# A change to a kernel

A Trainium2 kernel in Tile. Each change is traced through the code before it is run; then its result is given, and at the end why.

## The inputs

From the reference program:

~~~python
D_MODEL = 1024
BATCH = 1
SEQ = 1024
DEPTH = 1
PLE_DIM = 256
HEAD_DIM = 64
FOX_HEADS = 8
SB_HEADS = 8
FOX_WIDTH = FOX_HEADS * HEAD_DIM
SB_WIDTH = SB_HEADS * HEAD_DIM
D_FF = 2816
Q_BLOCK = 128
EPS = 1e-6
FORGET_BIAS_INIT = 2.0
IN_SIZES = (FOX_WIDTH, FOX_WIDTH, FOX_WIDTH, FOX_HEADS, SB_WIDTH, SB_WIDTH, SB_WIDTH, D_MODEL, D_MODEL)
IN_WIDTH = 3 * FOX_WIDTH + FOX_HEADS + 3 * SB_WIDTH + 2 * D_MODEL
kernel_name = "hybrid_fox_stickbreak_macaron_ple"
_drawn_inputs = setup_inputs
def setup_inputs(seed: int = 0) -> dict:
    key = jax.random.key(seed)
    ks = jax.random.split(key, 24)
    def w(k, shape, fan_in):
        return jax.random.normal(k, shape, jnp.float32) * (fan_in ** -0.5)
    def gain(k, shape):
        return 1.0 + 0.05 * jax.random.normal(k, shape, jnp.float32)
    L = DEPTH
    return {
        "x": jax.random.normal(ks[0], (BATCH, SEQ, D_MODEL), jnp.float32),
        "p": jax.random.normal(ks[1], (DEPTH, BATCH, SEQ, PLE_DIM), jnp.float32),
        "ffn1_norm": gain(ks[2], (L, D_MODEL)),
        "ffn1_w_gate": w(ks[3], (L, D_MODEL, D_FF), D_MODEL),
        "ffn1_w_up": w(ks[4], (L, D_MODEL, D_FF), D_MODEL),
        "ffn1_w_down": w(ks[5], (L, D_FF, D_MODEL), D_FF),
        "mix_norm": gain(ks[6], (L, D_MODEL)),
        "w_in": w(ks[7], (L, D_MODEL, IN_WIDTH), D_MODEL),
        "forget_bias": FORGET_BIAS_INIT + 0.1 * jax.random.normal(ks[8], (L, FOX_HEADS), jnp.float32),
        "q_norm": gain(ks[9], (L, HEAD_DIM)),
        "k_norm": gain(ks[10], (L, HEAD_DIM)),
        "w_branch_fox": w(ks[11], (L, FOX_WIDTH, D_MODEL), FOX_WIDTH),
        "w_branch_sb": w(ks[12], (L, SB_WIDTH, D_MODEL), SB_WIDTH),
        "w_out": w(ks[13], (L, D_MODEL, D_MODEL), D_MODEL),
        "ffn2_norm": gain(ks[14], (L, D_MODEL)),
        "ffn2_w_gate": w(ks[15], (L, D_MODEL, D_FF), D_MODEL),
        "ffn2_w_up": w(ks[16], (L, D_MODEL, D_FF), D_MODEL),
        "ffn2_w_down": w(ks[17], (L, D_FF, D_MODEL), D_FF),
        "ple_norm": gain(ks[18], (L, D_MODEL)),
        "w_ple_gate": w(ks[19], (L, D_MODEL, D_MODEL), D_MODEL),
        "w_ple_proj": w(ks[20], (L, PLE_DIM, D_MODEL), PLE_DIM),
    }
def setup_inputs(seed=0):
    import zlib
    import numpy as np
    out = dict(_drawn_inputs(seed))
    spreads = {}
    factors = {'ffn1_norm': 2.688,
     'forget_bias': 33.536,
     'q_norm': 7.221,
     'k_norm': 7.121,
     'ffn2_norm': 3.37,
     'ple_norm': 56.208}
    for name, (base, spread) in spreads.items():
        noise = np.random.default_rng([zlib.crc32(name.encode()), seed]).standard_normal(out[name].shape)
        drawn = base * np.exp(spread * noise) if base else spread * noise
        out[name] = __import__('jax').numpy.asarray(drawn.astype(out[name].dtype))
    for name, factor in factors.items():
        out[name] = (out[name] * factor).astype(out[name].dtype)
    return out
~~~

## The kernel

This version passes the check below. Parts that the changes do not touch are left out, as marked.

~~~python
from contextlib import ExitStack
from itertools import chain as seq, islice
import types
import concourse.bass as bass
import concourse.tile as tile
from concourse import mybir
from concourse._compat import with_exitstack
from concourse.masks import make_identity
F32 = mybir.dt.float32
F32R = mybir.dt.float32r
BF16 = mybir.dt.bfloat16
AF = mybir.ActivationFunctionType
# ... lines 13 to 15 left out
P = 128
S = 1024
D = 1024
FF = 2816
KD = D // P
NT = S // P
NF = FF // 256
HD = 64
NH = 8
EPS = 1e-6
# ... lines 26 to 37 left out
):
    nc = tc.nc
    cp = ctx.enter_context(tc.tile_pool(name="const", bufs=1))
    st = ctx.enter_context(tc.tile_pool(name="stats", bufs=4))
    sb = ctx.enter_context(tc.tile_pool(name="sb", bufs=2))
    pp = ctx.enter_context(tc.tile_pool(name="pp", bufs=2, space=bass.MemoryType.PSUM))
    dp = ctx.enter_context(tc.tile_pool(name="dram", bufs=1, space=bass.MemoryType.DRAM))
# ... lines 45 to 48 left out
    def slot(tag, shape, dt=F32):
        pad = -shape[-1] % 16
        t = sb.tile([*shape[:-1], shape[-1] + pad], dt, tag=tag, bufs=BUFS[tag], name=nm(tag))
        return t[:, :, :shape[-1]] if pad else t
    def stat(shape, tag, bufs=4):
        return st.tile(shape, F32, tag=tag, bufs=bufs, name=nm(tag))
    ring = [0, 0, 0]
    def bank(tag):
        return pp.tile([P, 512], F32, tag=tag, bufs=PSUM[tag], name=nm("ps"))
# ... lines 58 to 63 left out
    last = {}
    manual = [False]
    def pe(ins):
        order("pe", ins)
# ... lines 68 to 71 left out
        last[key] = ins
    def f(ap):
        return ap.bitcast(F32)
    def run(steps):
        for _ in steps:
            pass
    def weave(steps, side):
        done = 0
        for _ in steps:
# ... lines 81 to 84 left out
    def split(hi, lo, src, eng_hi, eng_lo, ordered=False):
# ... lines 86 to 92 left out
    def wraw_load(pieces, nk, n, tag="RAW"):
        raw = slot(tag, [P, nk, n])
        c = 0
        for src in pieces:
# ... lines 97 to 100 left out
    def wsplit(raw, nk, n, tags=("WH", "WL"), eng_lo=nc.gpsimd):
# ... lines 102 to 107 left out
    def wlow(raw, hi, nk, n, tag, eng_lo=nc.gpsimd):
# ... lines 109 to 130 left out
    ones1 = cp.tile([P, 1], F32, name="ones1")
    nc.vector.memset(ones1[:], 1.0)
    gains = cp.tile([P, 4, KD], F32, name="gains")
    for i, gain in enumerate((ffn1_norm, mix_norm, ffn2_norm, ple_norm)):
        nc.scalar.dma_start(gains[:, i, :], gain[0])
    xd = dp.tile([KD, P, S], F32, name="x_mid")
    pd = dp.tile([KD, P, S], F32, name="p_proj")
    yd = dp.tile([8, 2, P, S], F32, name="y_pairs")
# ... lines 139 to 192 stand in the diff
    def load_res(X, src, half, b):
        nc.sync.dma_start(X[half][:, 4 * b:4 * b + 4, :], src[4 * b:4 * b + 4, :, half * 512:half * 512 + 512].rearrange("k p n -> p k n"))
# ... lines 195 to 227 stand in the diff
            norm_sq(N[0], t)
# ... lines 229 to 276 stand in the diff
        eng.tensor_add(s12[:, 0, :], g1[:, 1, :], g2[:, 1, :])
        eng.tensor_sub(s12[:, 1, :], s12[:, 0, :], g1[:, 0, :])
        eng.tensor_sub(s34[:, 0, :], g1[:, 0, :], g1[:, 1, :])
        eng.tensor_sub(s34[:, 1, :], g2[:, 0, :], s12[:, 1, :])
# ... lines 281 to 283 left out
    def make_down(wdown, hid, chunks, scale, sum_tags):
        D_ = {}
        OP = {}
        A_ = {}
# ... lines 288 to 312 left out
        def load_hid(c, i, held=None):
            raw = A_[c, i] = []
# ... lines 315 to 330 left out
        def prep(c, i):
            wt = D_[c, *((0, 0), (1, 0), ("t2",), ("t1",), (1, 1), (0, 1), (1, 0))[i]]
            for which, src in ((1, wt), (0, A_.pop((c, i), ()))):
                k = 0
                for s in src:
                    k = operand(c, i, which, k, s)
            if c + 1 < len(chunks):
                if i == 3:
                    wd_block(c + 1, 0, 0, ("WH", "WH"))
                    wd_block(c + 1, 1, 0, (("RAW", "RAW"), ("WL", "WL"))[(c + 1) % 2])
                elif i == 5:
                    wd_block(c + 1, 0, 1, ("T", "T"))
                    wd_block(c + 1, 1, 1, ("T", "T"))
            if c and i < 2 or i in (3, 4):
                wd_sums(c, (1, 2, None, 3, 4)[i])
        def product(c, i, X):
            g = 0 if i in (0, 2, 5, 6) else 1
            fresh = i in (0, 1, 3)
            if fresh:
                groups[g] = [bank(t) for t in (("sc", "sc", "sc", "av"), ("pt", "pf", "pt", "pf"))[g]]
            act, wt = OP.pop((c, i))
            nk = chunks[c][1] - chunks[c][0]
            half, d = PR[i][2]
            def matmuls(t):
                n = 0
                for a, b in ((0, 0), (0, 1), (1, 0)):
                    for k in range(nk):
                        pe(nc.tensor.matmul(groups[g][t][:], wt[:, b, k, t * P:(t + 1) * P], act[:, a, k, :], start=(fresh and n == 0), stop=(i in (6, 1, 4) and n == 3 * nk - 1), skip_group_check=True))
                        n += 1
            def evict(t):
                xs = X[half][:, d * 4 + t, :]
                if scale == 1.0:
                    nc.vector.tensor_add(xs, groups[g][t][:], xs)
                else:
                    nc.vector.scalar_tensor_tensor(xs, groups[g][t][:], scale, xs, ALU.mult, ALU.add)
# ... lines 366 to 372 stand in the diff
        return seqn + [(n, 1), (n - 1, 4), (n, 2), (n, 6), (n, 5), (n, 7), (n - 1, 3), (n, 3), (n, 4)]
    def make_up(N, src, nm_, tags, first_fn, first_done=None, over=None):
        B = {}
        W, hls, E = {}, {}, {}
        turns = {"hl": 0}
        def load(n):
            W[n] = {"r": [slot(t, [P, 4, 256]) for t in tags["raw"].get(n, (("WH", "WH"), ("KH", "KL"))[n % 2])]}
            for kh in range(2):
                nc.sync.dma_start(W[n]["r"][kh][:], src(n)[:, 4 * kh:4 * kh + 4, :])
        def part(n, m):
            r = W[n]["r"]
            one, two = slice(0, P), slice(P, 256)
            if m in (6, 7):
                return W[n]["s"][:, 7 - m]
# ... lines 387 to 407 stand in the diff
            W[n]["s"] = slot(tags["sum"].get(n, "RAW"), [P, 2, 4, P])
            a11, a21, a22, s3, s2 = part(n, 1), part(n, 5), part(n, 4), part(n, 7), part(n, 6)
            eng.tensor_sub(s3, a11, a21)
            eng.tensor_add(a21, a21, a22)
            eng.tensor_sub(s2, a21, a11)
        def last_sum(n, eng=nc.gpsimd):
            eng.tensor_sub(part(n, 2), part(n, 2), part(n, 6))
        def prep(n, m, eng=nc.vector):
            if m == (2 if n == 3 else 1) and n > 2:
# ... lines 417 to 423 stand in the diff
                last_sum(n)
            if m == 3:
                if n + 2 < nm_:
                    load(n + 2)
# ... lines 428 to 510 stand in the diff
                for q in range(4):
                    combo_s(q, 7)
# ... lines 513 to 523 stand in the diff
        LA = 4
        nm_ = 2 * NF
        seqn = up_order(nm_)
        U = make_up(N, lambda n: wsrc[n % 2][:, :, n // 2 * 256:n // 2 * 256 + 256], nm_, tags, AF.Silu)
        E = U.E
        def evict(n, m, ps):
            up, j = n % 2, n // 2
            if m == 1:
                E[n] = [slot(t, [P, 2, 512]) for t in (("GF", "RN"), ("Y", "Y"))[up]]
            e1, e2 = E[n]
# ... lines 534 to 567 left out
        with tc.manual_schedule():
            U.evict = evict
            entry(U)
            for s, (n, m) in enumerate(seqn):
# ... lines 572 to 575 left out
                if n % 2 and m == (4 if n == 1 else 3) and n < nm_ - 1:
                    hidden_sums(n, ("PT", "PT"))
                if s + LA < len(seqn):
                    if seqn[s + LA] == (nm_ - 2, 3):
                        down.wd_block(0, 0, 0, ("WH", "WH"))
                        down.load_hid(0, 0)
                if (n, m) == (nm_ - 1, 7):
                    down.wd_block(0, 1, 0, ("RAW", "RAW"))
                    down.load_hid(0, 1)
                    down.prep(0, 0)
                elif (n, m) == (nm_ - 1, 3):
# ... lines 587 to 596 stand in the diff
                if s and s + 2 < len(steps):
                    down.load_hid(*steps[s + 2])
                if s != 1 and s + 1 < len(steps):
                    down.prep(*steps[s + 1])
                matmuls, evict_down = down.product(c, i, X)
# ... lines 602 to 613 left out
                final = c == len(down.chunks) - 1
# ... lines 615 to 623 left out
    def wload_nat(w, cols, tags=(("WH", "WL"), ("WH", "WL")), eng_lo=nc.gpsimd):
# ... lines 625 to 628 left out
    hT = []
# ... lines 630 to 663 left out
    def v_units(col, extra, cell, new_bank=fill_bank):
        n = 256 + extra
        add_load(cell, lambda: mix_nat([(col, col + n)], NAT))
        def unit(t):
# ... lines 668 to 673 left out
            src = ps[:, :256].rearrange("p (h d) -> p h d", h=4)
# ... lines 675 to 678 left out
    def fox_qk_units(pair, cell, tags=NAT, sq_tag="PT", new_bank=fill_bank):
        add_load(cell, lambda: mix_nat([(FQ + pair * P, FQ + pair * P + P), (FK + pair * P, FK + pair * P + P)], tags))
        def unit(t):
# ... lines 682 to 689 left out
            src = ps[:, :256].rearrange("p (s h d) -> p s h d", s=2, h=2)
# ... lines 691 to 703 left out
    def fill_stacks(stacks, ps, cs, gain=None):
        Q, KH, KL = stacks
# ... lines 706 to 712 left out
        for dst, src in ((Q[a, cs], KH[a, cs]), (Q[b, cs], KL[a, cs]), (KH[a, cs], KH[b, cs]), (KL[a, cs], KL[b, cs])):
# ... lines 714 to 751 left out
    def p_units(d, pT, new_bank):
        cell = {}
        add_load(cell, lambda: wload([kp(w_ple_proj[0])[:, :, d * 512:d * 512 + 512]], 2, 512))
        def fetch():
            weights(cell, 1)
            for k in range(2):
                pT[k] = slot("RAW", [P, S])
                nc.sync.dma_start(pT[k][:], p[0, 0, k * P:(k + 1) * P, :])
            return
            yield
# ... lines 762 to 785 left out
    def forget_logs(wk):
# ... lines 787 to 791 left out
        e, d, s, s2, acc = (wk[:, i, :] for i in range(5))
        nc.scalar.activation(e, y, AF.Abs)
        nc.scalar.activation(e, e, AF.Exp, scale=-1.0)
# ... lines 795 to 814 left out
        ps = [bank("sc"), bank("sc")]
# ... lines 816 to 828 left out
    def pop(upto=None):
        n = 1 + (len(pend) > 5)
        while pend and (n if upto is None else pend[0][:2] <= upto):
            pend.pop(0)[2]()
            n -= 1
# ... lines 834 to 837 left out
    def scores(step, fill):
        step["pr"] = []
        Q, KH, KL = step["st"]["st"]
        fox = step["fox"]
        def row(i):
# ... lines 843 to 845 left out
            T = slot("T", [P, S])
# ... lines 847 to 900 left out
    def apply(step, fill):
# ... lines 902 to 904 left out
        av = bank("av")
        pts = {}
        def transposes(kpair):
# ... lines 908 to 915 left out
            pt = slot("PT", [P, 2, 512], F32R)
            high = nc.scalar.copy(pt[:, 0, :width], ps[:, :width])
# ... lines 918 to 920 left out
            def low():
                ins = nc.vector.tensor_sub(pt[:, 1, :width], ps[:, :width], f(pt[:, 0, :width]))
                if not step["fox"]:
                    order("dve", ins)
            return low
        def values(kpair):
            pt = pts[kpair]
# ... lines 928 to 939 left out
        def turn_and_scan(kpair):
            low = transposes(kpair)
# ... lines 942 to 959 left out
        Y = step["y"]
# ... lines 961 to 963 left out
        def add():
# ... lines 965 to 981 left out
    def mix_start():
# ... lines 983 to 987 left out
        pieces = [[kp(win)[:, 4 * kh:4 * kh + 4, a:a + n] for a, n in cols] for cols in (((FV + 256, 256 + NH),), ((FQ + q0, P), (FK + q0, P))) for kh in range(2)]
        raws = {}
        N, Xs = [], []
        def gate_out(n, i, e):
            nc.sync.dma_start(gd[2 * n + i].rearrange("p (h n) -> p h n", h=2), e[:])
        def load_qk(i):
            if i == 0:
                raws["qk"] = [wraw_load(pieces[2 + kh], 4, 256, ("KH", "KL")[kh]) for kh in range(2)]
# ... lines 996 to 1003 stand in the diff
            if m == 1:
                E[n] = [slot(t, [P, 2, 512]) for t in ("GF", "RN")]
            e1, e2 = E[n]
            if m == 1:
                nc.scalar.copy(e1[:, 0, :], ps[:])
            elif m == 6:
                nc.scalar.copy(e1[:, 1, :], ps[:])
            elif m == 7:
                nc.scalar.copy(e2[:, 1, :], ps[:])
                nc.vector.tensor_add(e2[:, 1, :], e2[:, 1, :], F.bank_of[n, "d"][:])
                nc.scalar.activation(e2[:, 1, :], e2[:, 1, :], AF.Sigmoid)
            elif m == 2:
                nc.vector.tensor_add(e1[:, 0, :], e1[:, 0, :], ps[:])
            elif m == 3:
                nc.vector.tensor_add(e1[:, 1, :], e1[:, 1, :], ps[:])
                nc.scalar.activation(e1[:], e1[:], AF.Sigmoid)
                gate_out(n, 0, e1)
            elif m == 4:
                nc.scalar.activation(e2[:, 0, :], ps[:], AF.Sigmoid)
                gate_out(n, 1, e2)
        F.evict = evict
# ... lines 1025 to 1031 stand in the diff
            L = len(seqn)
            for s, (n, m) in enumerate(seqn):
                evict(n, m, F.product(n, m))
                F.begin(s)
                if s + 4 < L:
                    F.prep(*seqn[s + 4])
                if s == L - 16:
                    raws["v"] = [wraw_load(pieces[kh], 4, 256 + NH, "PT") for kh in range(2)]
                elif s == L - 5:
                    mx["v"]["w"] = [wsplit(raws["v"][kh], 4, 256 + NH, ("T", "WL")) for kh in range(2)]
                elif s == L - 2:
                    mx["qk"]["w"] = [wsplit(raws["qk"][kh], 4, 256, tags[kh]) for kh in range(2)]
# ... lines 1044 to 1050 stand in the diff
    def attention():
        fox_pairs = FOX_PAIRS
        vf1, vf0, vs0, vs1 = mx["v"], {}, {}, {}
        qk = [mx["qk"]] + [{} for _ in range(3)]
        stacks = [{} for _ in range(16)]
# ... lines 1056 to 1076 left out
        wk = slot("KL", [P, 6, NT * NH])
        sums = forget_logs(wk)
# ... lines 1079 to 1156 left out
        for half in range(2):
# ... lines 1158 to 1181 left out
    def fox_branch_units():
        cells = [{} for _ in range(5)]
        for m in range(5):
            add_load(cells[m], lambda m=m: wload([kp(w_branch_fox[0])[:, :, m * P:(m + 1) * P]], 4, P))
        def unit(m, half):
            if half == 0:
                A.append(slot(("Q", "KH", "KL", "Y", "GF")[m], [P, S]))
            a = A[m]
            ps = bank("pf")
# ... lines 1191 to 1251 stand in the diff
    nc.sync.dma_start(gqk[HD:P, :], k_norm[0].unsqueeze(1))
    nc.vector.tensor_scalar(gqk[0:HD, :], gqk[0:HD, :], HD ** -0.5, None, ALU.mult)
    attention()
    od = dp.tile([4, P, 7, 512], F32, name="branch_sums")
    xm = dp.tile([KD, P, S], F32, name="x_mix")
    xe = dp.tile([KD, P, S], F32, name="x_end")
    for m in range(5, KD):
        w = wload([kp(w_branch_fox[0])[:, :, m * P:(m + 1) * P]], 4, P)
        A.append(slot(("RN", "Q", "KH")[m - 5], [P, S]))
        for half in range(2):
            ps = bank(("sc", "sc", "sc", "pf", "pt", "pf")[2 * (m - 5) + half])
# ... lines 1263 to 1269 stand in the diff
        nc.sync.dma_start(gs[m][:], gd[KD + m].rearrange("p (h n) -> p h n", h=2))
        if KD + m in raw_gates:
            nc.scalar.activation(gs[m][:], gs[m][:], AF.Sigmoid)
    load_gate(0)
    w = wload([kp(w_branch_sb[0])[:, :, 0:P]], 4, P)
    for m in range(KD):
        nw = None
        if m + 1 < KD:
# ... lines 1278 to 1284 stand in the diff
            oproj.prep(0, 0)
        elif m == 7:
            oproj.wd_block(0, 1, 0, ("RAW", "RAW"))
        g = gs[m]
        for half in range(2):
# ... lines 1290 to 1299 left out
    N = []
    def second_entry(F):
# ... lines 1302 to 1308 left out
        for i in range(7):
            if 0 < i < 5:
                oproj.load_hid(0, i + 2)
            if 1 < i < 6:
                oproj.prep(0, i + 1)
            matmuls, evict = oproj.product(0, i, Xm)
            if i == 0:
                for t in range(4):
                    matmuls(t)
                oproj.wd_sums(0, 1)
                oproj.wd_sums(0, 2)
                oproj.prep(0, 2)
# ... lines 1321 to 1327 stand in the diff
                up_step(N, Xm, xm, F, i, t)
        up_first(N, F)
# ... lines 1330 to 1356 stand in the diff
            if m == 1:
                nc.scalar.copy(e1[:, 0, :], ps[:])
            elif m == 6:
                nc.scalar.copy(e1[:, 1, :], ps[:])
            elif m == 7:
                nc.scalar.copy(e2[:, 1, :], ps[:])
# ... lines 1363 to 1403 stand in the diff
        "forget_bias", "q_norm", "k_norm", "w_branch_fox", "w_branch_sb", "w_out", "ffn2_norm",
        "ffn2_w_gate", "ffn2_w_up", "ffn2_w_down", "ple_norm", "w_ple_gate", "w_ple_proj"]
_OUTS = [((1, 1024, 1024), "float32")]
def kernel(**inputs):
# ... lines 1408 to 1414 left out
    for name in _INS:
# ... lines 1416 to 1418 left out
        elif name in ("ffn1_norm", "mix_norm", "ffn2_norm", "ple_norm"):
# ... lines 1420 to 1422 left out
        args.append(nc.dram_tensor(f"in_{name}_dram", a.shape, _mybir.dt.from_np(a.dtype), kind="ExternalInput").ap())
    for i, (shape, dtype) in enumerate(_OUTS):
        dt = _mybir.dt.from_np(_np.dtype(dtype))
        args.append(nc.dram_tensor(f"out_{i}_dram", shape, dt, kind="ExternalOutput").ap())
# ... lines 1427 to 1431 left out
~~~

## The check

Each version is built for the chip and then run in the instruction-level simulator with its race detector on. The run must end, and the outputs must be finite and agree with the reference within bounds. A version can fail by a data race, a semaphore race, a deadlock, NaN or inf, wrong values, a read of memory that it has not written, or a refusal by the build. The simulator fills memory that was never written with NaN and refuses most reads of bytes that still belong to an earlier tile. Tile gives a tile its slot at its first write; tiles of one tag take their slots in the order in which the code first writes them, while other ready work may be reordered; a deadlock over slots is found when the kernel is built.

## Change 1, to the kernel above

~~~diff
--- before.py
+++ after.py
@@ -139,54 +139,56 @@
     gd = dp.tile([16, P, S], F32, name="gates")
     fd = dp.tile([NH, S], F32, name="forget_sums")
     ad = [dp.tile([NF, P, 7, 512], F32, name=f"hidden_{i}") for i in range(2)]
-    def norm_begin(X, i, tags):
-        return {"x": X, "g": gains[:, i, :], "tags": tags, "s": {}}
-    def norm_at(N, k):
-        if "w" in N:
-            i, j = k % 4, k // 4
-            if i not in N["w"]:
-                N["w"][i] = slot(N["tags"][i], [P, 2, 512])
-            return N["w"][i][:, j, :]
-        i, j = divmod(k, 2)
-        if i not in N["s"]:
-            N["s"][i] = slot(N["tags"][i], [P, 2, 512])
-        return N["s"][i][:, j, :]
-    def norm_sq(N, k, eng=nc.gpsimd):
-        d = norm_at(N, k)
+    def scratch():
+        return {"t": [slot("PT", [P, 2, 512]) for _ in range(2)], "n": 0}
+    def norm_begin(X, i, half, q, tags=("Q", "Q", "KH", "KH")):
+        return {"x": X, "g": gains[:, i, :], "half": half, "q": q, "tags": tags, "w": {}}
+    def norm_sq(N, k, eng=nc.gpsimd, ps=None):
+        q = N["q"]
+        if ps is None and "acc" not in N:
+            d = N["acc"] = q["t"][0][:, N["half"], :]
+            nc.scalar.activation(d, N["x"][:, k, :], AF.Square, scale=D ** -0.5)
+            return
+        q["n"] += 1
+        d = q["t"][1][:, q["n"] % 2, :]
         nc.scalar.activation(d, N["x"][:, k, :], AF.Square, scale=D ** -0.5)
-        if "acc" in N:
+        if ps is None:
             eng.tensor_add(N["acc"], N["acc"], d)
-        else:
-            N["acc"] = d
+            return
+        for t in range(4):
+            pe(nc.tensor.matmul(ps[:, t:t + 1], d[:, t * P:(t + 1) * P], ones1[:], start=(k == 0 and t == 0), stop=(k == KD - 1), skip_group_check=True))
     def norm_sum(N, ps):
         acc = N.pop("acc")
         for t in range(4):
             pe(nc.tensor.matmul(ps[:, t:t + 1], acc[:, t * P:(t + 1) * P], ones1[:], start=True, stop=True))
+        norm_pow(N, ps)
+    def norm_pow(N, ps):
         rs = N["r"] = stat([P, 4], "rs")
-        nc.vector.tensor_scalar(rs[:], ps[:, 0:4], EPS, None, ALU.add)
+        nc.scalar.activation(rs[:], ps[:, 0:4], AF.Copy, bias=EPS)
         nc.gpsimd.tensor_tensor(rs[:], rs[:], mhalf[:, 0:4], ALU.pow)
     def norm_row(N, ps):
         rs = N.pop("r")
         for t in range(4):
             pe(nc.tensor.transpose(ps[:, t * P:(t + 1) * P], rs[:, t:t + 1].broadcast_to([P, P]), identf[:]))
         N["row"] = ps
+    def norm_at(N, k):
+        if N["half"] == 0:
+            return N["x"][:, k, :]
+        i, j = k % 4, k // 4
+        if i not in N["w"]:
+            N["w"][i] = slot(N["tags"][i], [P, 2, 512])
+        return N["w"][i][:, j, :]
     def norm_mul(N, k):
         nc.vector.scalar_tensor_tensor(norm_at(N, k), N["x"][:, k, :], N["g"][:, k:k + 1], N["row"][:], ALU.mult, ALU.mult)
     def norm_high(N, k):
         if "B" not in N:
             N["B"] = [slot("H", [P, 2, 4, 512], F32R) for _ in range(2)]
-        nc.scalar.copy(N["B"][k // 4][:, 0, k % 4, :], norm_at(N, k))
+        nc.scalar.copy(N["B"][k // 4][:, 0, k % 4, :], N["x"][:, k, :])
     def norm_low(N, k, eng=nc.vector):
         B = N["B"][k // 4]
-        eng.tensor_sub(B[:, 1, k % 4, :], norm_at(N, k), f(B[:, 0, k % 4, :]))
-    zero = []
-    def busy(src=None):
-        if src is None:
-            zero.append(slot("T", [P, P]))
-            nc.vector.memset(zero[0][:], 0.0)
-            zero.append(bank("av"))
-            return
-        pe(nc.tensor.matmul(zero[1][:], zero[0][:], src, start=True, stop=True))
+        eng.tensor_sub(B[:, 1, k % 4, :], N["x"][:, k, :], f(B[:, 0, k % 4, :]))
+    def claim(t):
+        nc.vector.memset(t[:, 0, 0:1], 0.0)
     def finished(X, dst, half, k):
         if k % 2:
             nc.sync.dma_start(dst[k - 1:k + 1, :, half * 512:half * 512 + 512].rearrange("k p n -> p k n"), X[half][:, k - 1:k + 1, :])
@@ -195,33 +197,34 @@
     def products(F):
         ps = F.product(1, 1)
         F.evict(1, 1, ps)
-        F.sums(1, nc.vector)
-        F.b(3)
         ps = F.product(1, 2)
-        F.prep(1, 5)
+        F.t(0)
+        F.t(1)
+        F.l(0)
+        F.evict(1, 2, ps)
         F.prep(2, 1)
-        F.evict(1, 2, ps)
-        for k in range(4):
-            F.t(k)
-            if k:
-                F.l(k - 1)
-                F.u(k - 1, nc.gpsimd)
+        F.t(2)
+        F.l(1)
+        F.t(3)
+        F.l(2)
         F.l(3)
-        F.u(3, nc.gpsimd)
+        F.prep(2, 2)
         F.plain(0, 1)
         for k in range(4):
-            F.v(k)
-            F.s(k, 6)
-        F.prep(2, 2)
+            F.u(k)
+            if k:
+                F.s(k - 1, 6)
         F.plain(1, 1)
+        F.s(3, 6)
         F.prep(1, 6)
-    def up_begin(N, X, gi, F, i, tags):
+    def up_begin(N, X, gi, F, i):
         if not N:
-            N.append(norm_begin(X[0], gi, tags[0]))
-            N.append(norm_begin(X[1], gi, tags[1]))
-            N[1]["w"] = {}
-        if i == 6:
+            q = scratch()
+            N.extend(norm_begin(X[half], gi, half, q) for half in range(2))
+        if i == 4:
             F.load(0)
+        elif i == 5:
+            F.load(1)
     def up_step(N, X, dst, F, i, t):
         if i == 1:
             finished(X, dst, 0, t)
@@ -229,48 +232,56 @@
         elif i == 4:
             finished(X, dst, 0, 4 + t)
             norm_sq(N[0], 4 + t, nc.vector if t == 3 else nc.gpsimd)
+            if t == 3:
+                F.prep(0, 1)
+                F.prep(0, 2)
         elif i == 5:
             if t == 0:
                 norm_sum(N[0], bank("pt"))
-            elif t == 1:
+            elif t == 2:
                 norm_row(N[0], bank("pf"))
-            for k in ((), (0, 1), (2, 3, 4), (5, 6, 7))[t]:
+            for k in ((), (), (0, 1, 2, 3), (4, 5, 6))[t]:
                 norm_mul(N[0], k)
             finished(X, dst, 1, 4 + t)
             norm_sq(N[1], 4 + t)
         elif i == 6:
             finished(X, dst, 1, t)
-            if t == 2:
-                F.prep(0, 1)
-            for k in ((0, 1), (2, 3, 4), (5, 6), (7,))[t]:
+            if t == 0:
+                norm_mul(N[0], 7)
+            for k in ((0, 1, 2), (3, 4), (5, 6), (7,))[t]:
                 norm_high(N[0], k)
             norm_sq(N[1], t, nc.vector if t == 3 else nc.gpsimd)
-            for k in ((0, 1), (2, 3, 4), (5, 6), (7,))[t]:
-                norm_low(N[0], k, nc.gpsimd if k in (4, 5) else nc.vector)
+            for k in ((0, 1, 2), (3, 4), (5, 6), (7,))[t]:
+                norm_low(N[0], k)
     def up_first(N, F):
-        F.load(1)
-        F.prep(0, 2)
+        F.load(2)
         F.plain(0, 0, (0,))
         norm_sum(N[1], bank("sc"))
         F.prep(0, 5)
-        F.prep(0, 4, nc.gpsimd)
+        F.prep(0, 4)
+        F.prep(1, 1)
+        F.prep(1, 2)
+        F.sums(1, nc.vector)
         F.plain(0, 0, (1,))
         norm_row(N[1], bank("av"))
+        F.prep(1, 5)
+        F.plain(1, 0)
+        combos(F)
+        products(F)
+    def combos(F):
         F.a(0)
-        F.plain(1, 0, (0,))
+        F.b(0, nc.gpsimd)
         F.a(1)
-        F.b(0)
-        F.prep(1, 1)
-        F.load(2)
-        F.plain(1, 0, (1,))
+        F.b(1, nc.gpsimd)
         F.a(2)
-        F.b(1)
-        F.prep(1, 2)
+        F.b(2, nc.gpsimd)
         F.a(3)
-        F.b(2)
-        products(F)
-    HOMES = {"12": "X", 3: ("T",) * 4, 5: "H", 6: "H", 7: "X", 4: "X"}
-    UP_TAGS = {"raw": {0: ("RAW", "RAW"), 1: ("WH", "WH"), 2: ("RAW", "RAW"), 3: ("WH", "WH"), 4: ("KH", "KL")}, "sum": {1: "WH", 2: "KL", 3: "KL"}, "w": ("Q", "Q", "KH", "KH"), "hl": ("WL", "WL", "WL", "KL") + ("PT",) * 4 + ("WL", "WL", "WL", "PT"), "B": HOMES}
+        for k in range(3):
+            F.b(k)
+        F.b(3, nc.vector)
+        F.b(3)
+    HOMES = {"12": ("T",) * 4, 3: "H", 5: "X", 6: "H", 7: ("T",) * 4, 4: "X"}
+    UP_TAGS = {"raw": {0: ("GF", "RN"), 1: ("WH", "WH"), 2: ("RAW", "RAW"), 3: ("WH", "WH"), 4: ("KH", "KL")}, "sum": {1: "WH", 2: "KL", 3: "KL"}, "hl": ("WL", "WL", "WL", "KL") + ("PT",) * 4 + ("WL", "WL", "WL", "PT"), "B": HOMES}
     PR = ((0, 0, (0, 0)), (1, 1, (0, 0)), (4, 2, (0, 1)), (3, 3, (1, 1)), (6, 4, (0, 1)), (5, 5, (1, 1)), (2, 6, (1, 0)))
     def block_sums(out, g1, g2, tags, eng=nc.gpsimd):
         s12, s34 = (slot(t, [P, 2, 512]) for t in tags)
@@ -366,7 +377,7 @@
             return matmuls, evict
         return types.SimpleNamespace(wd_block=wd_block, wd_sums=wd_sums, load_hid=load_hid, operand=operand, prep=prep, product=product, chunks=chunks)
     def up_order(nm_):
-        seqn = [(1, 5), (2, 1), (1, 6), (2, 2), (1, 7), (2, 6), (2, 5), (1, 3), (2, 7), (1, 4)]
+        seqn = [(2, 1), (1, 5), (2, 2), (1, 6), (1, 7), (2, 6), (2, 5), (1, 3), (2, 7), (1, 4)]
         for n in range(3, nm_ - 1):
             seqn += [(n, 1), (n - 1, 4), (n, 2), (n - 1, 3), (n, 6), (n, 5), (n, 7)]
         n = nm_ - 1
@@ -387,21 +398,21 @@
             return {1: r[0][:, :, one], 5: r[0][:, :, two], 2: r[1][:, :, one], 3: r[1][:, :, one], 4: r[1][:, :, two]}[m]
         def plain(f_, half, parts=(0, 1), out=True):
             if parts[0] == 0:
-                bank_of["plain"] = bank(("pt", "pf")[f_])
-            ps = bank_of["plain"]
+                bank_of["plain", f_] = bank(("pt", "pf")[f_])
+            ps = bank_of["plain", f_]
             i = 12 * parts[0]
             for kh in parts:
-                hl, rb = hls[0, ((1, 2), (5, 4))[f_][kh]], B[("12", 3)[kh]] if half else N[0]["B"][kh]
+                hl, rb = hls[0, ((1, 2), (5, 4))[f_][kh]], B[("12", 3)[kh]] if half else whole(N[0]["B"][kh])
                 for a, b in ((0, 0), (1, 0), (0, 1)):
                     for k in range(4):
-                        pe(nc.tensor.matmul(ps[:], hl[:, a, k, :], right(rb, b, k), start=(i == 0), stop=(i == 23)))
+                        pe(nc.tensor.matmul(ps[:], hl[:, a, k, :], rb[b](k), start=(i == 0), stop=(i == 23)))
                         i += 1
             if i == 24 and out:
                 silu(f_, half)
         def silu(f_, half):
             if 0 not in E:
                 E[0] = [slot(t, [P, 2, 512]) for t in ("GF", "RN")]
-            nc.scalar.activation(E[0][f_][:, half, :], bank_of.pop("plain")[:], first_fn)
+            nc.scalar.activation(E[0][f_][:, half, :], bank_of.pop(("plain", f_))[:], first_fn)
             if first_done is not None and half:
                 first_done(0, f_, E[0][f_])
         def sums(n, eng=nc.gpsimd):
@@ -417,7 +428,7 @@
                 sums(n, nc.vector if n == 3 else nc.gpsimd)
             k = turns["hl"]
             turns["hl"] += 1
-            tag = tags["hl"][k] if k < len(tags["hl"]) else ("WL", "WL", "WL", "Q", "Q", "PT")[k % 6]
+            tag = tags["hl"][k] if k < len(tags["hl"]) else tags.get("cycle", ("WL", "WL", "WL", "Q", "Q", "PT"))[k % 6]
             hl = hls[n, m] = slot(tag, [P, 2, 4, P], F32R)
             split(hl[:, 0], hl[:, 1], part(n, m), nc.scalar, eng)
             if m == 2 and n > 2:
@@ -428,83 +439,77 @@
                 elif over is not None:
                     over(n + 2 - nm_)
         bank_of = {}
-        def product(n, m):
+        def product(n, m, cols=slice(0, 512)):
             key = (n, {1: "b", 6: "b", 7: "b", 4: "b", 2: "a", 5: "d", 3: "d"}[m])
             if m in (1, 2, 5):
                 bank_of[key] = bank({"b": "sc", "a": "pt", "d": "pf"}[key[1]])
             ps = bank_of[key]
             first, final = m in (1, 2, 5), m in (4, 2, 3)
-            hl = hls.pop((n, m))
+            hl = hls[n, m]
+            if cols.stop == 512:
+                del hls[n, m]
             i = 0
             for a, b in ((0, 0), (0, 1), (1, 0)):
                 for k in range(4):
-                    pe(nc.tensor.matmul(ps[:], hl[:, a, k, :], rhs(m, b, k), start=(first and i == 0), stop=(final and i == 11), skip_group_check=True))
+                    pe(nc.tensor.matmul(ps[:, cols], hl[:, a, k, :], B[m][b](k)[:, cols], start=(first and i == 0), stop=(final and i == 11), skip_group_check=True))
                     i += 1
             return ps
-        def rhs(m, b, k):
-            return right(B[m], b, k)
+        def whole(t):
+            return lambda k: t[:, 0, k, :], lambda k: t[:, 1, k, :]
         def home(m):
             tag = tags["B"][m]
             if isinstance(tag, str):
-                return slot(tag, [P, 2, 4, 512], F32R)
-            return [slot(t, [P, 2, 512], F32R) for t in tag]
-        def right(t, b, k):
-            if isinstance(t, list):
-                return t[2 * b + k // 2][:, k % 2, :]
-            return t[:, b, k, :]
+                return whole(slot(tag, [P, 2, 4, 512], F32R))
+            t = [slot(x_, [P, 2, 512], F32R) for x_ in tag]
+            return lambda k: t[k // 2][:, k % 2, :], lambda k: t[2 + k // 2][:, k % 2, :]
+        def xk(half, k):
+            return norm_at(N[half], k)
         def high(m, k, src):
-            nc.scalar.copy(right(B[m], 0, k), src)
+            nc.scalar.copy(B[m][0](k), src)
         def low(m, k, src, eng=nc.vector):
-            eng.tensor_sub(right(B[m], 1, k), src, f(right(B[m], 0, k)))
-        t1s = {}
-        def t1(k):
-            if "t1" in tags:
-                if not t1s:
-                    t1s[0] = slot(tags["t1"], [P, 4, 512])
-                return t1s[0][:, k, :]
-            if k // 2 not in t1s:
-                t1s[k // 2] = slot(("RN", "GF")[k // 2], [P, 2, 512])
-            return t1s[k // 2][:, k % 2, :]
-        def wk(k, i):
-            return N[1]["w"][k][:, i, :]
+            eng.tensor_sub(B[m][1](k), src, f(B[m][0](k)))
         def combo_a(k):
             if k == 0:
-                B[1], B[2] = N[0]["B"]
+                B[1], B[2] = (whole(t) for t in N[0]["B"])
                 B[3] = home(3)
                 B["12"] = home("12")
             norm_mul(N[1], k)
             norm_mul(N[1], k + 4)
-            high("12", k, wk(k, 0))
-            high(3, k, wk(k, 1))
-        def combo_b(k):
-            low("12", k, wk(k, 0))
-            low(3, k, wk(k, 1), nc.gpsimd)
+            high("12", k, xk(1, k))
+            high(3, k, xk(1, k + 4))
+        def combo_b(k, eng=None):
+            if eng is not None:
+                low("12", k, xk(1, k), eng)
+            else:
+                low(3, k, xk(1, k + 4))
         def combo_t(k):
             if k == 0:
                 B[5] = home(5)
-            d = t1(k)
-            nc.vector.tensor_sub(d, wk(k, 0), f(right(B[1], 0, k)))
-            nc.vector.tensor_sub(d, d, f(right(B[1], 1, k)))
-            high(5, k, d)
+            nc.vector.tensor_sub(xk(0, k), xk(1, k), xk(0, k))
+            high(5, k, xk(0, k))
         def combo_l(k):
-            low(5, k, t1(k))
-        def combo_u(k, eng=nc.vector):
-            eng.tensor_sub(wk(k, 0), wk(k, 1), wk(k, 0))
-        def combo_v(k):
-            nc.vector.tensor_sub(wk(k, 1), wk(k, 1), t1(k))
+            low(5, k, xk(0, k))
+        def combo_u(k):
+            nc.vector.tensor_sub(xk(1, k), xk(1, k + 4), xk(1, k))
+            nc.vector.tensor_sub(xk(1, k + 4), xk(1, k + 4), xk(0, k))
+            if k == 0:
+                B[6] = home(6)
+            high(6, k, xk(1, k + 4))
         def combo_s(k, m):
+            if m == 6:
+                low(6, k, xk(1, k + 4))
+                return
             if k == 0:
-                B[m] = home(m)
-            high(m, k, wk(k, 7 - m))
-            low(m, k, wk(k, 7 - m))
+                B[7] = home(7)
+            high(7, k, xk(1, k))
+            low(7, k, xk(1, k))
         def combo_d(k):
-            nc.vector.tensor_sub(wk(k, 0), f(right(B[2], 0, k)), wk(k, 1))
-            nc.vector.tensor_add(wk(k, 0), wk(k, 0), f(right(B[2], 1, k)))
+            nc.vector.tensor_sub(xk(1, k), xk(0, k + 4), xk(1, k + 4))
         def combo_e(k):
             if k == 0:
                 B[4] = home(4)
-            high(4, k, wk(k, 0))
-            low(4, k, wk(k, 0))
+            high(4, k, xk(1, k))
+            low(4, k, xk(1, k))
         def begin(s):
             if s == 0:
                 sums(2, nc.vector)
@@ -513,11 +518,12 @@
             elif s == 2:
                 last_sum(1, nc.vector)
                 last_sum(2, nc.vector)
-            if 1 < s < 6:
-                combo_d(s - 2)
+            if 0 < s < 3:
+                combo_d(2 * s - 2)
+                combo_d(2 * s - 1)
             if 2 < s < 7:
                 combo_e(s - 3)
-        return types.SimpleNamespace(a=combo_a, b=combo_b, t=combo_t, l=combo_l, u=combo_u, v=combo_v, s=combo_s, load=load, prep=prep, sums=sums, last_sum=last_sum, plain=plain, silu=silu, product=product, begin=begin, E=E, B=B, bank_of=bank_of)
+        return types.SimpleNamespace(a=combo_a, b=combo_b, t=combo_t, l=combo_l, u=combo_u, s=combo_s, load=load, prep=prep, sums=sums, last_sum=last_sum, plain=plain, silu=silu, product=product, begin=begin, E=E, B=B, bank_of=bank_of)
     def ffn(N, wg, wu, wd, resid, hid, tags, entry, tail):
         wsrc = [kp(w[0]) for w in (wg, wu)]
         wdown = wd[0].rearrange("(j k p) n -> k p j n", k=2, p=P)
@@ -587,10 +593,11 @@
                     down.wd_block(0, 0, 1, ("T", "T"))
                     down.wd_block(0, 1, 1, ("T", "T"))
             down.load_hid(0, 2)
-            X = [slot("X", [P, KD, 512]) for _ in range(2)]
+            X = [slot("X", [P, KD, 512]) for _ in range(2)][::-1]
             def load_resid(half):
                 for b in range(2):
                     load_res(X, resid, half, b)
+            claim(X[1])
             load_resid(0)
             steps = [(c, i) for c in range(len(down.chunks)) for i in range(7)]
             for s, (c, i) in enumerate(steps):
@@ -996,8 +1003,8 @@
         cycle = ("WL", "WL", "WL", "Q", "Q", "PT")
         hl = ["WL", "WL", "WL", "KL"] + ["PT"] * 4 + ["WL", "WL", "WL", "PT"]
         hl += [cycle[k % 6] for k in range(12, 7 * NG - 6)] + ["WL", "WH", "WH", "Q"]
-        tags_g = {"raw": UP_TAGS["raw"], "sum": UP_TAGS["sum"], "w": UP_TAGS["w"], "hl": hl, "t1": "X",
-                  "B": {"12": "H", 3: "H", 5: ("Y", "Y", "T", "T"), 6: ("T",) * 4, 7: "X", 4: "X"}}
+        tags_g = {"raw": UP_TAGS["raw"], "sum": UP_TAGS["sum"], "hl": hl,
+                  "B": {"12": "H", 3: "H", 5: "X", 6: ("T",) * 4, 7: ("T", "T", "Y", "Y"), 4: "X"}}
         F = make_up(N, lambda n: kp(win)[:, :, GFOX + n * 256:GFOX + n * 256 + 256], NG, tags_g, AF.Sigmoid, gate_out, load_qk)
         E = F.E
         def evict(n, m, ps):
@@ -1025,7 +1032,7 @@
         def begin(i, X):
             if not Xs:
                 Xs.extend(X)
-            up_begin(N, X, 1, F, i, (("WL", "WL", "WL", "WH"), UP_TAGS["w"]))
+            up_begin(N, X, 1, F, i)
         def end():
             up_first(N, F)
             seqn = up_order(NG)
@@ -1044,7 +1051,7 @@
             for cell in loads[:2]:
                 cell[1] = None
             B0, B1 = N[0]["B"], (F.B["12"], F.B[3])
-            hT.extend([lambda a, k: B0[k // 4][:, a, k % 4, :], lambda a, k: B1[k // 4][:, a, k % 4, :]])
+            hT.extend([lambda a, k: B0[k // 4][:, a, k % 4, :], lambda a, k: B1[k // 4][a](k % 4)])
             for _, g in mx["u1"]:
                 run(g)
         return types.SimpleNamespace(begin=begin, step=lambda i, t: up_step(N, Xs, xd, F, i, t), end=end)
@@ -1191,61 +1198,70 @@
             yield from branch_steps(ps, 0, m, half, weights(cells[m]))
             gated(a[:, half * 512:half * 512 + 512], ps, 0, m, half)
         return [(12 * 0.216, unit(m, half)) for m in range(5) for half in range(2)]
-    X = [slot("X", [P, KD, 512]) for _ in range(2)]
+    X = [slot("X", [P, KD, 512]) for _ in range(2)][::-1]
     N = []
     xs = x[0].rearrange("(k p) n -> k p n", p=P)
     def first_entry(F):
         def load_x(half):
             for k in range(KD):
                 nc.sync.dma_start(X[half][:, k, :], xs[k, :, half * 512:half * 512 + 512])
+        claim(X[1])
         load_x(0)
         nc.scalar.activation(stat([P, 1], "ss")[:], mhalf[:, 0:1], AF.Silu)
-        busy()
         F.load(0)
         load_x(1)
         F.load(1)
-        N.append(norm_begin(X[0], 0, ("PT", "WL", "WL", "PT")))
-        N.append(norm_begin(X[1], 0, ("Q", "Q", "KH", "KL")))
-        N[1]["w"] = {}
+        q = scratch()
+        N.append(norm_begin(X[0], 0, 0, scratch()))
+        N.append(norm_begin(X[1], 0, 1, q, ("Q", "Q", "KH", "KL")))
+        ps = bank("sc")
         for k in range(KD):
-            norm_sq(N[0], k, nc.vector)
-            busy(X[0][:, k, :])
-        norm_sum(N[0], bank("pt"))
-        norm_row(N[0], bank("pf"))
+            norm_sq(N[0], k, ps=ps)
+        norm_pow(N[0], ps)
+        norm_row(N[0], bank("av"))
+        F.prep(0, 1)
         for k in range(4):
             norm_mul(N[0], k)
             norm_high(N[0], k)
-        F.prep(0, 1)
-        for k in range(4):
-            norm_low(N[0], k)
-        for k in range(4, 8):
-            norm_mul(N[0], k)
-            norm_high(N[0], k)
+        F.prep(0, 5)
+        norm_mul(N[0], 4)
+        norm_high(N[0], 4)
+        norm_low(N[0], 0)
+        norm_mul(N[0], 5)
+        norm_high(N[0], 5)
+        norm_low(N[0], 1)
+        norm_sq(N[1], 0)
+        norm_sq(N[1], 1)
+        norm_mul(N[0], 6)
+        norm_high(N[0], 6)
+        norm_low(N[0], 2)
+        norm_mul(N[0], 7)
+        norm_high(N[0], 7)
+        norm_low(N[0], 3)
         F.prep(0, 2)
-        for k in range(4, 8):
-            norm_low(N[0], k, nc.gpsimd if k in (5, 7) else nc.vector)
-        F.prep(0, 5)
-        F.plain(0, 0, (0,))
+        norm_sq(N[1], 2)
+        norm_low(N[0], 4)
+        norm_low(N[0], 5)
+        norm_sq(N[1], 3)
         F.prep(0, 4)
-        for k in range(KD):
-            norm_sq(N[1], k, nc.vector if k > 5 else nc.gpsimd)
+        norm_low(N[0], 6)
+        norm_low(N[0], 7)
+        for k in range(4, KD):
+            norm_sq(N[1], k)
+        F.plain(0, 0, (0,), False)
+        F.plain(1, 0, (0,), False)
         F.plain(0, 0, (1,))
-        F.plain(1, 0, (0,))
         norm_sum(N[1], bank("sc"))
         F.prep(1, 1)
+        F.prep(1, 2)
+        F.sums(1, nc.vector)
         F.plain(1, 0, (1,))
         norm_row(N[1], bank("av"))
-        F.a(0)
-        F.a(1)
-        F.b(0)
-        F.prep(1, 2)
+        F.prep(1, 5)
         F.load(2)
-        F.a(2)
-        F.b(1)
-        F.a(3)
-        F.b(2)
+        combos(F)
         products(F)
-    tags = {"raw": {1: ("KH", "KL")}, "sum": {}, "w": ("Q", "Q", "KH", "KL"), "hl": ("WL", "WL", "WL", "WH") + ("PT",) * 4 + ("WL", "WL", "WL", "PT"), "B": HOMES}
+    tags = {"raw": {1: ("KH", "KL")}, "sum": {}, "hl": ("WL", "WL", "WL", "WH") + ("PT",) * 4 + ("WL", "WL", "WL", "PT"), "B": HOMES}
     ffn(N, ffn1_w_gate, ffn1_w_up, ffn1_w_down, xs, ad[0], tags, first_entry, mix_start())
     gqk = cp.tile([P, 1], F32, name="gqk")
     nc.sync.dma_start(gqk[0:HD, :], q_norm[0].unsqueeze(1))
@@ -1263,7 +1279,7 @@
             run(branch_steps(ps, 0, m, half, w))
             gated(A[m][:, half * 512:half * 512 + 512], ps, 0, m, half)
     oproj = make_down(w_out[0].rearrange("(j k p) n -> k p j n", k=2, p=P), od, [(0, 4)], 1.0, ("WH", "PT"))
-    Xm = [slot("X", [P, KD, 512]) for _ in range(2)]
+    Xm = [slot("X", [P, KD, 512]) for _ in range(2)][::-1]
     gs = {}
     def load_gate(m):
         gs[m] = slot(("T", "T", "T", "T", "KL", "Q", "T", "T")[m], [P, 2, 512])
@@ -1278,7 +1294,7 @@
             load_gate(m + 1)
             nw = wload([kp(w_branch_sb[0])[:, :, (m + 1) * P:(m + 2) * P]], 4, P)
         if 1 < m < 6:
-            load_res(Xm, xd, *((0, 0), (0, 1), (1, 1), (1, 0))[m - 2])
+            load_res(Xm, xd, *((1, 1), (1, 0), (0, 0), (0, 1))[m - 2])
         if m == 4:
             oproj.wd_block(0, 0, 0, ("Y", "Y"))
         elif m == 6:
@@ -1321,7 +1337,7 @@
                 for t in range(4):
                     evict(t)
                 continue
-            up_begin(N, Xm, 2, F, i, (("WL", "Y", "WL", "WL"), UP_TAGS["w"]))
+            up_begin(N, Xm, 2, F, i)
             for t in range(4):
                 matmuls(t)
                 evict(t)
@@ -1330,27 +1346,36 @@
     def ple_start():
         N, Xs, T = [], [], {}
         todo = [(0, 0), (0, 1), (1, 1), (1, 0), (2, 1), (3, 0), (3, 1), (2, 0)]
-        tags_p = {"raw": UP_TAGS["raw"], "sum": UP_TAGS["sum"], "w": UP_TAGS["w"], "hl": UP_TAGS["hl"], "t1": "X",
-                  "B": {"12": "H", 3: "H", 5: ("T",) * 4, 6: "X", 7: "X", 4: "H"}}
+        tags_p = {"raw": UP_TAGS["raw"], "sum": UP_TAGS["sum"], "hl": UP_TAGS["hl"], "cycle": ("WL", "WL", "WL", "PT", "PT", "PT"),
+                  "B": {"12": "H", 3: "H", 5: "X", 6: ("T",) * 4, 7: "H", 4: "X"}}
+        lag = []
         def fetch():
             if todo:
                 n, i = todo.pop(0)
-                r = T[n, i] = [slot(t, [P, 2, 512]) for t in (("KH", "KH") if (n, i) == (2, 0) else ("T", "Y"))]
+                tag = "KH" if (n, i) == (2, 0) else ("Y", "T")[len(T) % 2]
+                r = T[n, i] = [slot(tag, [P, 2, 512]) for _ in range(2)]
                 for t, src in zip(r, (pd, xe)):
                     nc.sync.dma_start(t[:], src[2 * n + i].rearrange("p (h n) -> p h n", h=2))
-        def finish(n, i, e, hs=slice(0, 2), eng=nc.gpsimd, more=True):
-            pt, xt = T[n, i]
-            eng.tensor_mul(e[:, hs], e[:, hs], pt[:, hs])
-            eng.tensor_add(e[:, hs], e[:, hs], xt[:, hs])
-            nc.sync.dma_start(out[0, (2 * n + i) * P:(2 * n + i + 1) * P, :].rearrange("p (h n) -> p h n", h=2)[:, hs], e[:, hs])
-            if more:
-                fetch()
-                if (n, i) == (2, 1):
+        def finish(n, i, e, h=slice(0, 2), cols=slice(0, 512), more=True):
+            def work():
+                pt, xt = T[n, i]
+                nc.vector.tensor_mul(e[:, h, cols], e[:, h, cols], pt[:, h, cols])
+                nc.vector.tensor_add(e[:, h, cols], e[:, h, cols], xt[:, h, cols])
+                nc.sync.dma_start(out[0, (2 * n + i) * P:(2 * n + i + 1) * P, :].rearrange("p (h n) -> p h n", h=2)[:, h, cols], e[:, h, cols])
+                if more:
                     fetch()
+                    if (n, i) == (2, 1):
+                        fetch()
+            lag.append(work)
+        def catch_up():
+            while lag:
+                lag.pop(0)()
         F = make_up(N, lambda n: kp(w_ple_gate[0])[:, :, n * 256:n * 256 + 256], 4, tags_p, AF.Sigmoid, finish)
         E = F.E
         h0, h1 = slice(0, 1), slice(1, 2)
         def evict(n, m, ps):
+            done = lag[:]
+            lag.clear()
             if m == 1:
                 E[n] = [slot(t, [P, 2, 512]) for t in ("GF", "RN")]
             e1, e2 = E[n]
@@ -1363,41 +1388,46 @@
                 nc.vector.tensor_add(e2[:, 1, :], e2[:, 1, :], F.bank_of[n, "d"][:])
                 nc.scalar.activation(e2[:, 1, :], e2[:, 1, :], AF.Sigmoid)
                 if n == 3:
-                    finish(n, 1, e2, h1, nc.vector, False)
+                    finish(n, 1, e2, h1, more=False)
             elif m == 2:
                 nc.vector.tensor_add(e1[:, 0, :], e1[:, 0, :], ps[:])
                 if n == 3:
                     nc.scalar.activation(e1[:, 0, :], e1[:, 0, :], AF.Sigmoid)
-                    finish(n, 0, e1, h0, nc.vector, False)
+                    finish(n, 0, e1, h0, more=False)
             elif m == 3:
                 nc.vector.tensor_add(e1[:, 1, :], e1[:, 1, :], ps[:])
-                if n == 3:
-                    nc.scalar.activation(e1[:, 1, :], e1[:, 1, :], AF.Sigmoid)
-                    finish(n, 0, e1, h1, nc.vector, False)
-                else:
-                    nc.scalar.activation(e1[:], e1[:], AF.Sigmoid)
-                    finish(n, 0, e1)
-            elif m == 4:
+                hs = h1 if n == 3 else slice(0, 2)
+                nc.scalar.activation(e1[:, hs], e1[:, hs], AF.Sigmoid)
+                finish(n, 0, e1, hs, more=n < 3)
+            elif m == 4 and n < 3:
                 nc.scalar.activation(e2[:, 0, :], ps[:], AF.Sigmoid)
-                if n == 3:
-                    finish(n, 1, e2, h0, nc.vector, False)
-                else:
-                    finish(n, 1, e2)
+                finish(n, 1, e2)
+            for work in done:
+                work()
         F.evict = evict
+        def last(ps, cols):
+            e2 = E[3][1]
+            nc.scalar.activation(e2[:, 0, cols], ps[:, cols], AF.Sigmoid)
+            finish(3, 1, e2, h0, cols, False)
         def begin(i, X):
             if not Xs:
                 Xs.extend(X)
-            up_begin(N, X, 3, F, i, (("WL", "WL", "WL", "WH"), UP_TAGS["w"]))
+            up_begin(N, X, 3, F, i)
         def end():
             fetch()
             fetch()
             up_first(N, F)
             seqn = up_order(4)
-            for s, (n, m) in enumerate(seqn):
+            for s, (n, m) in enumerate(seqn[:-1]):
                 evict(n, m, F.product(n, m))
                 F.begin(s)
                 if s + 4 < len(seqn):
                     F.prep(*seqn[s + 4])
+            for cols in (slice(0, 256), slice(256, 512)):
+                ps = F.product(3, 4, cols)
+                catch_up()
+                last(ps, cols)
+            catch_up()
         return types.SimpleNamespace(begin=begin, step=lambda i, t: up_step(N, Xs, xe, F, i, t), end=end)
     ffn(N, ffn2_w_gate, ffn2_w_up, ffn2_w_down, xm, ad[1], UP_TAGS, second_entry, ple_start())
 _INS = ["x", "p", "ffn1_norm", "ffn1_w_gate", "ffn1_w_up", "ffn1_w_down", "mix_norm", "w_in",
~~~

### Trace

1. The hunks in order.
   - Norm helpers: `scratch()` makes two `PT` tiles. Half 0 is normalised in place in `X[0]`; half 1 goes to `Q`/`KH` tiles. `norm_pow` adds EPS on ScalarE. `busy` goes and `claim` comes.
   - `products`, `up_begin`, `up_step`, `up_first`, `combos`: new order, with `F.load(0)` and `F.prep(0, 1)`/`F.prep(0, 2)` at down step 4. Raw 0 moves to `GF`/`RN`, and the homes change.
   - `up_order` puts (2,1) first. `plain` keeps one bank per function. `product` gets `cols`. `B` holds pairs of functions. The combos work on `xk`.
   - The X lists are reversed, in down with `claim(X[1])`. The gate and ple tag tables change.
   - `first_entry` is rewritten. `load_res` order changes.
   - ple: deferred `finish`, new fetch tags, last product in two column halves.

2. Is the square sum in `first_entry` right in one bank? `start=(k == 0 and t == 0)` clears the bits of the whole bank once. At k=0, t=1..3 write other columns whose bits are clear, so they overwrite; k=1..7 add; `stop` comes at k=7. This matches the Trainium skill, PSUM page: `first_mm` only on the first matmul of the bank, with disjoint columns. `d` alternates over halves of `q["t"][1]`. `q["t"][0]` of that scratch is never written or read.

3. The shared scratch in `up_step`: N[0] accumulates in `t[0][:, 0, :]` and N[1] in `t[0][:, 1, :]`. `"acc" not in N` makes the first square of each half write rather than add. `norm_sum(N[0])` at i=5, t=0 pops only N[0]'s. No read precedes its write.

4. In-place normalisation: does anyone still need the raw X[0]? By `PR`, the first row half 0 is complete after i=4; `finished` has issued its DMA for pair 6,7 at i=4, t=3. `norm_mul(N[0], ...)` starts at i=5, t=2, a tracked write after read. Index 7 is multiplied at i=6, t=0 and its `norm_high` comes at t=3. The residual is read back from DRAM through `load_res` or, in ple, by `fetch`. This closes.

5. Combo algebra, k=0: `xk(0,0)` = B12−B11. `combo_u`: `xk(1,0)` = B22−B12, then `xk(1,4)` = B22−(B12−B11). Home 6 takes `xk(1,4)` and home 7 takes `xk(1,0)`, as old `wk(k, 7 - m)` did. `combo_d` writes `xk(1,k)` = B21−`xk(1,4+k)`, the old formula with hi+lo replaced by the value itself. It runs at s=1 for k=0,1 and s=2 for k=2,3; `combo_s(q, 7)` read `xk(1,q)` at s=0. `combo_e(0)` is at s=3 and `combo_e(3)` at s=6; (1,4), the first user of B[4], is index 9. B[6] is first used at index 3 and B[7] at 4. The values hold.

6. Operands ready? Before the loop (2,1), (1,5), (2,2), (1,6) must be prepared: `up_first` does (1,5), `products` does (2,1), (2,2), (1,6). s=0 then prepares (1,7), index 4. `first_entry` has (0,1) and (0,5) ready before the two `plain(..., (0,), False)` calls and (0,2), (0,4) before parts (1,). `bank_of["plain", f_]` keeps pt and pf apart, and `silu` pops the same key.

7. X slots. Home 5 is first written in `combo_t(0)`, after `a(3)` made the last read of X[1]. Home 4 is written at s=3, after `combo_d(3)` at s=2 made the last read of X[0]. If the reversal or claim were missing, the release order might matter. Down then writes X[1] first through `claim`, taking the slot of B[5], which is free before B[4], whose last use is (n,4). All bytes of X[1] are overwritten by the later load, so the memset leaves nothing.

8. T, H and Y. Old gate tags kept 5 in two T with 6 in four T, so six T are available. New gate: 6 takes four and 7 two, plus Y,Y. New ple: second fetch two T, 6 four T. HOMES: four T for "12", dead after `plain(1, 1)`, then four for 7. H: B1, B2, 3, 6 make four, the number used before. In ple, 7 takes the H of "12", dead after `plain(1, 1)`; old home 4 also reused it.

9. GF/RN for raw 0: E[0] is written in `silu` of `plain(0, 0, (1,))`, and all four parts of raw 0 have been split by `F.prep(0, 4)` before. Could `F.load(0)` at step 4 wait for a slot released only by `down.prep(c, 6)`, with `F.prep(0, 1)` queued before it on ScalarE? That would be a cycle. The tags of `load_hid` and `operand` are left out, so the printed lines do not show it. The WL slots it takes were held by the old norm tiles at the same steps.

10. PT: two scratch tiles now live through down. `BUFS` and down's tags are left out. In `up_first`, N[1]'s scratch is last read by `norm_sum`, before (1,1) takes PT. (2,1) is prepared after products (1,1) and (1,2).

11. Deferred `finish` in ple. `evict(2, 1)` writes E[2]'s GF tile with `nc.scalar.copy` before the deferred work on E[0] is issued; E[1] holds another GF slot. If GF has two slots, the copy waits for E[0]'s multiply, add and output DMA. Those sit on VectorE and sync behind nothing that needs the copy: E[0]'s sigmoid is earlier on ScalarE, and T[0,0] was fetched in `end`. So it is a stall rather than a cycle.

12. Fetch tags: 0 Y, 1 T, 2 Y (1,1), 3 T (1,0), 4 Y (2,1). `finish(1, 0)` runs first and issues fetch 4, which waits for Y held by (1,1). Its release is the VectorE add after product (1,4); T[1,1] was loaded earlier and raw 3 also. Sync merely stalls. Fetch 5 is T, 6 is Y after (2,1), 7 is KH. Each entry exists before its work reads it.

13. Last product: columns 0:256 finish, ScalarE reads them, then PE writes 256:512 of the same bank. By the Trainium skill, PSUM page, this would collide if unordered; the framework serialises two engines on one bank. `start` is false, so no bits are cleared. `hls[3, 4]` is deleted only when `cols.stop == 512`. The last E[3] half is handled by `last`, and `catch_up` drains all.

14. `hT` now calls `B1[k // 4][a](k % 4)`, matching the pairs; B0 remains tiles. No stale `right`, `rhs`, `busy`, `wk` of make_up or `F.v` remains in printed lines. The Copy activation with a constant bias reads PSUM and writes SBUF, which ScalarE may do.

15. Weighing: values, bit state and first writes close. The remaining hazard is a slot cycle, in the hidden down tags with the early `F.prep(0, 1)`; nothing printed makes one. The riskiest visible new access is E[2]'s GF write ahead of E[0]'s deferred finish, closed because that work is on VectorE and sync and does not need the copy. The forecast is a pass.

Verdict before the run: it passes the check (chance of passing: 75 in 100).

### Result

The version passed the check.

## Why change 1 passed

A near version deadlocked:

~~~text
DeadlockException: Deadlock detected!
Tile KL_70_568 (needed by I-570, InstDMACopy from kernel.py::392) is waiting for a slot of tag 'KL' of pool 'sb' (bufs=2); all of that tag's slots are held by KL_42_345, KL_7_129.
Tile X_67_561 (needed by I-562, InstTensorCopy from kernel.py::468) is waiting for a slot of tag 'X' of pool 'sb' (bufs=2); all of that tag's slots are held by X_1_101, X_47_384.
If the tiles on a line above must be live at the same time, raise bufs= for their tag or give some of them another tag.
  line 1456, in kernel: with _tile.TileContext(nc) as tc:
~~~

From that version to this one:

~~~diff
--- before.py
+++ after.py
@@ -519,6 +519,7 @@
                 last_sum(1, nc.vector)
                 last_sum(2, nc.vector)
-            if 1 < s < 6:
-                combo_d(s - 2)
+            if 0 < s < 3:
+                combo_d(2 * s - 2)
+                combo_d(2 * s - 1)
             if 2 < s < 7:
                 combo_e(s - 3)
@@ -593,5 +594,5 @@
                     down.wd_block(0, 1, 1, ("T", "T"))
             down.load_hid(0, 2)
-            X = [slot("X", [P, KD, 512]) for _ in range(2)]
+            X = [slot("X", [P, KD, 512]) for _ in range(2)][::-1]
             def load_resid(half):
                 for b in range(2):
@@ -1198,5 +1199,5 @@
             gated(a[:, half * 512:half * 512 + 512], ps, 0, m, half)
         return [(12 * 0.216, unit(m, half)) for m in range(5) for half in range(2)]
-    X = [slot("X", [P, KD, 512]) for _ in range(2)]
+    X = [slot("X", [P, KD, 512]) for _ in range(2)][::-1]
     N = []
     xs = x[0].rearrange("(k p) n -> k p n", p=P)
@@ -1279,5 +1280,5 @@
             gated(A[m][:, half * 512:half * 512 + 512], ps, 0, m, half)
     oproj = make_down(w_out[0].rearrange("(j k p) n -> k p j n", k=2, p=P), od, [(0, 4)], 1.0, ("WH", "PT"))
-    Xm = [slot("X", [P, KD, 512]) for _ in range(2)]
+    Xm = [slot("X", [P, KD, 512]) for _ in range(2)][::-1]
     gs = {}
     def load_gate(m):
~~~

The tightest place is tag `X`, which the message gives as `bufs=2`. `combo_t` puts B[5] in one slot after `combo_a` ends its reads of X[1]. X[0] keeps the other slot, because `combo_d` reads `xk(0, k + 4)` in place. `combo_e(0)`, at s=3, is the first write of `home(4)`, also `X`. This version runs `combo_d(2 * s - 2)` and `combo_d(2 * s - 1)` at s=1 and s=2, so k=0..3 are done and X[0] is free by s=3.

The near version ran `combo_d(s - 2)` at s=2..5. At s=3 the `nc.scalar.copy` in `high(4, 0)` needs X[0]'s slot, while `combo_d(2)` and `combo_d(3)` still have to read X[0] at s=4 and s=5. On VectorE they stand behind `low(4, 0)`, which needs that copy. The message fits: `X_67_561` is likely B[4], and the held `X_1_101` and `X_47_384` are likely X[0] and B[5]. The waiting `KL` load is likely raw 3, issued by `prep(1, 3)` at s=3. If the number in each name counts tiles in creation order, `KL_7_129` is raw 1's second tile, whose last read is `prep(1, 4)` at s=5, behind the same stall. `KL_42_345` is then the norm tile read by `combo_d(3)` and `combo_e(3)`.

The rule comes from the code and the message: a slot must be released by work that neither needs the next tile's first write nor stands behind work that needs it. Whether the `[::-1]` edits were needed on their own was not run.

On a chip. No chip run of this version is shown, and a pass in the simulator leaves that open.

The trace in hindsight. The forecast was right. Step 7 decided it: "Home 4 is written at s=3, after `combo_d(3)` at s=2", with the indices in step 5. Recounted: d runs k=0,1 at s=1 and k=2,3 at s=2; e starts at s=3; (1,4) is index 9. Step 15 ranked the `GF` write as riskiest, whereas the near run points to `X`.

Steps 8 to 12 rested on left-out `BUFS` and down tags. The pass settles their doubts about a slot cycle for this build, including the early `F.prep(0, 1)` and the deferred `finish`. It settles nothing about the need for the reversed X lists.

To carry over. When a change keeps a source tile live by computing in place, list its last read and the first write of the tile of that tag that must take its slot, step by step, and check that no last read needs that write or stands, on the engines involved, behind work that needs it.
